# A change to a kernel

A Trainium2 kernel in Tile. Each change is traced through the code before it is run; then its result is given, and at the end why.

## The inputs

From the reference program:

~~~python
D_MODEL = 1024
BATCH = 1
SEQ = 256
DEPTH = 2
N_MIXERS = 2
N_SSM_LAYERS = (DEPTH + 1) // 2
N_ATTN_LAYERS = DEPTH // 2
SSM_WIDTH = D_MODEL
SSM_GROUP = 16
SSM_GROUPS = SSM_WIDTH // SSM_GROUP
SSM_STATE = 64
DT_MIN = 1e-3
DT_MAX = 1e-1
HEAD_DIM = 128
N_HEADS = D_MODEL // HEAD_DIM
ATTN_WIDTH = N_HEADS * HEAD_DIM
ROT_DIM = HEAD_DIM // 4
ROPE_THETA = 500000.0
MOBA_BLOCK = 256
MOBA_TOPK = 3
Q_CHUNK = 128
NORM_EPS = 1e-6
CHUNK = 64
SUB_CHUNK = 16
POOL_WIDTH = 512
POOL_GROUPS = 4
POOL_WINDOWS = (2, 4, 8, 16)
POOL_GROUP_DIM = POOL_WIDTH // POOL_GROUPS
HGRN_HEADS = 4
HGRN_EXPAND = 128
HGRN_HEAD_DIM = 128
HGRN_FORGET = HGRN_HEADS * HGRN_EXPAND
HGRN_INPUT = HGRN_HEADS * HGRN_HEAD_DIM
N_BRANCHES = 2
D_IN = POOL_WIDTH + 2 * HGRN_FORGET + 2 * HGRN_INPUT + N_BRANCHES * D_MODEL
D_FF = 2816
EPS = 1e-6
_drawn_inputs = setup_inputs
def setup_inputs(seed=0):
    out = dict(first_inputs(seed))
    for name, value in second_inputs(seed + 1).items():
        if name != "x":
            out[name + "_2"] = value
    return out
def setup_inputs(seed=0):
    import zlib
    import numpy as np
    out = dict(_drawn_inputs(seed))
    spreads = {}
    factors = {'norm_g': 5.89,
     'ssm_a_re': 8.0,
     'ssm_b_re': 3.524,
     'ssm_b_im': 3.595,
     'ssm_c_re': 3.57,
     'ssm_c_im': 3.528,
     'ssm_b_glu': 8.0,
     'attn_q_gain': 8.0,
     'attn_k_gain': 8.0,
     'lb_logits_2': 183.042,
     'hgrn_norm_2': 192.795,
     'ffn1_norm_2': 8.0,
     'ffn1_w_gate_2': 3.776,
     'ffn1_w_up_2': 3.54,
     'ffn1_w_down_2': 3.532,
     'mix_norm_2': 32.544,
     'pool_scale_2': 64.0,
     'ffn2_norm_2': 8.0,
     'ffn2_w_gate_2': 3.787,
     'ffn2_w_up_2': 3.546,
     'ffn2_w_down_2': 3.543}
    for name, (base, spread) in spreads.items():
        noise = np.random.default_rng([zlib.crc32(name.encode()), seed]).standard_normal(out[name].shape)
        drawn = base * np.exp(spread * noise) if base else spread * noise
        out[name] = __import__('jax').numpy.asarray(drawn.astype(out[name].dtype))
    for name, factor in factors.items():
        out[name] = (out[name] * factor).astype(out[name].dtype)
    return out
~~~

## The kernel

This version passes the check below. Parts that the changes do not touch are left out, as marked.

~~~python
from contextlib import ExitStack, contextmanager
from itertools import zip_longest
import numpy as np
import concourse.bass as bass
import concourse.tile as tile
from concourse import mybir
F32 = mybir.dt.float32
F32R = mybir.dt.float32r
I32 = mybir.dt.int32
U8 = mybir.dt.uint8
AF = mybir.ActivationFunctionType
ALU = mybir.AluOpType
AX = mybir.AxisListType
PSUM = bass.MemoryType.PSUM
P = 128
T = 256
D = 1024
KC = D // P
# ... lines 19 to 22 left out
class Core:
    def __init__(self, tc, ctx):
        self.tc = tc
        self.nc = tc.nc
        self.const = ctx.enter_context(tc.tile_pool(name="const", bufs=1))
        self.wp = ctx.enter_context(tc.tile_pool(name="wp", bufs=4))
        self.ap = ctx.enter_context(tc.tile_pool(name="ap", bufs=1))
        self.ps = ctx.enter_context(tc.tile_pool(name="ps", bufs=4, space=PSUM))
        self.n = 0
    def name(self, s):
        self.n += 1
        return f"{s}_{self.n}"
    @contextmanager
    def after(self, *ins):
        with ExitStack() as st:
            for i in ins:
                st.enter_context(self.tc.issue_after(i.ins))
            yield
    def c(self, shape, name, dtype=F32):
        return self.const.tile(shape, dtype, tag=name, name=name)
    def e(self, shape, name, dtype=F32):
        return self.ap.tile(shape, dtype, tag="e", name=self.name(name), bufs=8)
    def f(self, shape, name, dtype=F32):
        return self.ap.tile(shape, dtype, tag="f", name=self.name(name), bufs=5)
    def big(self, shape, name, dtype=F32):
        return self.ap.tile(shape, dtype, tag="big", name=self.name(name), bufs=1)
    def s(self, shape, name, bufs=4):
        return self.ap.tile(shape, F32, tag="s", name=self.name(name), bufs=8)
    def psum(self, tag, shape, name):
        return self.ps.tile(shape, F32, tag=tag, name=self.name(name), bufs=4)
    def raw(self, src, kc, cols):
        raw = self.wp.tile([P, kc, cols], F32, tag="raw", name=self.name("raw"), bufs=3)
# ... lines 55 to 62 stand in the diff
        nc.vector.tensor_tensor(lo, raw, hi.bitcast(F32), op=ALU.subtract)
        return hi, lo
    def mm3(self, out, w, x, start, stop):
        nc = self.nc
        (wh, wl), (xh, xl) = w, x
# ... lines 68 to 80 stand in the diff
        for m in range(2):
            for k in range(kc):
                self.mm3(acc[:, m], [a[:, k, m * P:(m + 1) * P] for a in x], [a[:, k] for a in w],
                         k == 0, k == kc - 1)
        return acc
    def split(self, hi, lo, x):
        self.nc.scalar.copy(hi, x)
        self.nc.vector.tensor_tensor(lo, x, hi.bitcast(F32), op=ALU.subtract)
    def split_scaled(self, hi, lo, x, g):
# ... lines 90 to 92 left out
    def rsqrt(self, x, n):
# ... lines 94 to 96 left out
        nc.vector.tensor_scalar(y.bitcast(I32), x.bitcast(I32), -0.5, 1597463007.0, op0=ALU.mult, op1=ALU.add)
        for _ in range(3):
            nc.vector.tensor_tensor(a, x, y, op=ALU.mult)
            nc.vector.scalar_tensor_tensor(a, a, -0.5, y, op0=ALU.mult, op1=ALU.mult)
            nc.vector.scalar_tensor_tensor(y, a, 1.5, y, op0=ALU.add, op1=ALU.mult)
        return y
    def col_stats(self, sq, blocks, n):
        nc = self.nc
        st = self.psum("acc", [P, blocks, 2], "st")
        for b in range(blocks):
            nc.tensor.matmul(st[:, b], sq[:, b * P:(b + 1) * P], self.ones[:, 0:2], start=True, stop=True)
        x = self.s([P, blocks], "ms")
        nc.vector.tensor_scalar(x, st[:, :, 0], 1.0 / n, EPS, op0=ALU.mult, op1=ALU.add)
        return self.rsqrt(x, blocks)
    def rows(self, col, blocks):
        ps = self.psum("acc", [P, blocks * P], "row")
        for b in range(blocks):
            self.nc.tensor.matmul(ps[:, b * P:(b + 1) * P], col[:, b:b + 1].broadcast_to([P, P]), self.ident,
                                  start=True, stop=True)
        return ps
# ... lines 117 to 126 left out
    def rstd(self, sq, half=False):
        col = self.col_stats(sq, 2, D)
        ps = self.rows(col, 2)
        r = self.ap.tile([P, T], F32, tag="rstd", name=self.name("rstd"), bufs=2)
        self.nc.vector.tensor_copy(r, ps)
        if half:
            r2 = self.ap.tile([P, T], F32, tag="rstd", name=self.name("rstd2"), bufs=2)
            self.nc.scalar.mul(r2, ps, 0.5)
            return col, r, r2
        return col, r
# ... lines 137 to 144 left out
def ffn(K, h, g, w_gate, w_up, w_down):
# ... lines 146 to 149 left out
    acc = [K.psum("acc", [P, 2, T], "acc") for _ in range(3)]
    hid = []
    R = None
    def down(j, mp, w, first, last):
        for m in range(2):
            for k in range(2):
                c0 = (2 * mp + m) * P
                K.mm3(acc[mp][:, m], [a[:, k, c0:c0 + P] for a in w], [hid[j][:, i, k] for i in range(2)],
                      first and m == 0 and k == 0, last and m == 1 and k == 1)
    for j in range(NP):
        wg = K.slab(w_gate[:, j * 256:(j + 1) * 256], KC, 256)
        pg = K.gemm(wg, xg, KC)
        if R is None:
            _, R, R05 = K.rstd(sq, True)
            acc.append(K.psum("acc", [P, 2, T], "acc"))
        wu = K.slab(w_up[:, j * 256:(j + 1) * 256], KC, 256)
        pu = K.gemm(wu, xg, KC)
        t = K.f([P, 2, T], "ft")
        nc.vector.tensor_tensor(t, pg, bc2(R), op=ALU.mult)
# ... lines 169 to 171 left out
        K.split(hh[:, 0], hh[:, 1], t)
        hid.append(hh)
        if 1 <= j <= NP - TAIL:
            w = K.slab(w_down[(j - 1) * 256:j * 256, :], 2, D)
            for mp in range(4):
                down(j - 1, mp, w, j == 1, False)
    w = [K.slab(w_down[j * 256:(j + 1) * 256, :], 2, D) for j in range(NP - TAIL, NP)]
    for mp in range(4):
        for i, j in enumerate(range(NP - TAIL, NP)):
            down(j, mp, w[i], False, j == NP - 1)
        t = K.f([P, 2, T], "ft")
        nc.vector.tensor_tensor(t, acc[mp], bc2(R05), op=ALU.mult)
        nc.vector.tensor_add(h[:, 2 * mp:2 * mp + 2], h[:, 2 * mp:2 * mp + 2], t)
G = 64
NS = 64
CH = 16
# ... lines 188 to 194 stand in the diff
    def load():
        s = len(ws)
        ws.append(K.raw(w_in[:, s * 256:(s + 1) * 256], KC, 256))
# ... lines 198 to 208 stand in the diff
    raw = K.e([P, 2, 2, NPR, CH], "bc")
    for i, b in enumerate((b_re, b_im)):
        nc.sync.dma_start(raw[:, 0, i], b.rearrange("(q g) p c -> (g p) q c", g=2))
    load()
    cin = K.e([P, 2, KC, 2, NS], "cin")
    for i, c in enumerate((c_re, c_im)):
        nc.sync.dma_start(cin[:, i, :, 0], c.rearrange("(m g) c p -> (g c) m p", m=KC))
    load()
    dsk = K.s([P, KC], "dsk")
    nc.gpsimd.dma_start(dsk, d_skip.rearrange("(m c) -> c m", c=P))
    bx = [K.e([P, 2, 8, L, 2 * CH], "bx") for _ in range(4)]
# ... lines 220 to 231 stand in the diff
        nc.tensor.transpose(pt[:, i], prm[:, i], K.ident[:NPR, :NPR])
    h = K.h
    for k in range(0, KC, 2):
        tp = K.psum("acc" if k < 4 else "ps", [P, 2, 2, P], "xp")
        for i in range(2):
            for tt in range(2):
                nc.tensor.transpose(tp[:, i, tt], xt[tt][:, (k + i) * P:(k + i + 1) * P], K.ident)
        nc.scalar.copy(h[:, k:k + 2], tp.rearrange("p i t c -> p i (t c)"))
    xg = K.e([P, KC, T], "xg")
    for k in range(KC):
        nc.scalar.activation(xg[:, k], h[:, k], AF.Copy, scale=gcol[:, 0, k:k + 1])
    sq = []
    for k in range(0, KC, 4):
        s4 = K.f([P, 4, T], "sq")
        for i in (0, 2):
            nc.scalar.square(s4[:, i:i + 2], h[:, k + i:k + i + 2])
            sq.append(s4[:, i:i + 2])
    def proj(s):
        w = ws[s]
        acc = K.psum("ps", [P, 2, T], "g")
        for m in range(2):
            for k in range(KC):
                nc.tensor.matmul(acc[:, m], w[:, k, m * P:(m + 1) * P], xg[:, k], start=k == 0, stop=k == KC - 1)
        return acc
    us = [proj(0)]
    pr = K.f([P, 24, NPR], "pr")
    n = [0]
    def new():
        n[0] += 1
# ... lines 261 to 267 stand in the diff
    def tt(out, a, b, op=ALU.mult):
        V.tensor_tensor(out, a, b, op=op)
    def ts(out, a, s1, s2, op0=ALU.mult, op1=ALU.add):
        V.tensor_scalar(out, a, s1, s2, op0=op0, op1=op1)
    def stt(out, a, s, b, op0=ALU.mult, op1=ALU.add):
        V.scalar_tensor_tensor(out, a, s, b, op0=op0, op1=op1)
    def horner(out, v, coef):
        V.tensor_scalar(out, v, coef[-1], None, op0=ALU.mult)
        for c in coef[-2::-1]:
            yield
            stt(out, out, c, v, ALU.add, ALU.mult)
    def expm1(v, two):
        ts(v, v, 88.0, -87.0, ALU.min, ALU.max)
        yield
        ts(t0, v, 1.4426950408889634, MAGIC)
        yield
        V.tensor_scalar(t0, t0, -MAGIC, None, op0=ALU.add)
        yield
        stt(t1, t0, -0.693359375, v)
        yield
        stt(t1, t0, 2.12194440054690583e-4, t1)
        yield
        yield from horner(em, t1, [1.0, 1 / 2, 1 / 6, 1 / 24, 1 / 120, 1 / 720, 1 / 5040, 1 / 40320])
        ts(two.bitcast(I32), t0, 127.0, 8388608.0, ALU.add, ALU.mult)
    def powers():
        V.tensor_copy(pr[:, 0:3], pt)
        yield
        yield from expm1(dt, t2)
        yield
        stt(dt, em, 1.0, t2, ALU.add, ALU.mult)
        yield
        tt(mag, lr, dt)
        tt(th, li, dt)
        yield
        yield from expm1(mag, t2)
        yield
        stt(mag, em, 1.0, t2, ALU.add, ALU.mult)
        tt(em, em, t2)
        ts(t0, th, 0.15915494309189535, MAGIC)
        yield
        stt(em, t2, -1.0, em, ALU.add, ALU.add)
        V.tensor_scalar(t0, t0, -MAGIC, None, op0=ALU.add)
        yield
        stt(r, t0, -6.28125, th)
        yield
        stt(r, t0, -0.0019350051879882812, r)
        yield
        stt(r, t0, -3.0199159819842837e-07, r)
        yield
        V.tensor_scalar(r, r, 0.5, None, op0=ALU.mult)
        yield
        tt(t0, r, r)
        yield
        fact = [float(np.prod(np.arange(1.0, i + 1))) for i in range(16)]
        for _ in zip_longest(horner(t1, t0, [(-1.0) ** i / fact[2 * i + 1] for i in range(1, 7)]),
                             horner(t2, t0, [(-1.0) ** i / fact[2 * i] for i in range(1, 7)])):
            yield
        yield
        stt(sn, t1, 1.0, r, ALU.add, ALU.mult)
        ts(t2, t2, 1.0, 2.0, ALU.add, ALU.mult)
        yield
        tt(t1, t2, sn)
        tt(t2, sn, sn)
        tt(den, lr, lr)
        tt(ai, t1, mag)
        stt(cm, t2, -2.0, mag, ALU.mult, ALU.mult)
        tt(t0, li, li)
        tt(ar, mag, cm, ALU.add)
        tt(nr, em, cm, ALU.add)
        tt(den, den, t0, ALU.add)
        tt(t2, ai, li)
        V.reciprocal(den, den)
        tt(t1, nr, lr)
        tt(t0, ai, lr)
        tt(t1, t1, t2, ALU.add)
        tt(t2, nr, li)
        tt(fr, t1, den)
# ... lines 345 to 361 stand in the diff
        yield
        V.tensor_add(sq[2], sq[2], sq[3])
        yield
        V.tensor_add(sq[0], sq[0], sq[2])
        yield
        V.tensor_add(sq[0][:, 0], sq[0][:, 0], sq[0][:, 1])
        yield
        st = K.psum("acc", [P, 2, 2], "st")
        for i in range(2):
            nc.tensor.matmul(st[:, i], sq[0][:, 0, i * P:(i + 1) * P], K.ones[:, 0:2], start=True, stop=True)
        ms = K.s([P, 2], "ms")
        V.tensor_scalar(ms, st[:, :, 0], 1.0 / D, EPS, op0=ALU.mult, op1=ALU.add)
        yield
        y, a = K.s([P, 2], "rs"), K.s([P, 2], "ra")
        V.tensor_scalar(y.bitcast(I32), ms.bitcast(I32), -0.5, 1597463007.0, op0=ALU.mult, op1=ALU.add)
        yield
        for _ in range(3):
            tt(a, ms, y)
            yield
            stt(a, a, -0.5, y, ALU.mult, ALU.mult)
# ... lines 382 to 391 stand in the diff
    nm = norm()
    for _ in pw:
# ... lines 394 to 423 stand in the diff
    def evac_u(s):
# ... lines 425 to 471 stand in the diff
        br, bi = (c[:, None, :, :].broadcast_to([P, n, 2, w]) for c in (a[:, 0:2], a[:, 2:4]))
# ... lines 473 to 545 stand in the diff
            for q in range(4):
                dst, src = y[32 * q:32 * q + 32, 2 * b:2 * b + 2, t], yy[32 * t:32 * t + 32, :, q]
# ... lines 548 to 604 stand in the diff
    V = K.nc.vector
    gb = K.s([P, 2, RH], "gb")
    K.nc.gpsimd.dma_start(gb, gain[0:2 * RH].rearrange("(o a c) -> o a c", o=1, a=2).broadcast_to([P, 2, RH]))
    col = K.c([P, 1], name + "c")
    K.nc.gpsimd.dma_start(col, gain.rearrange("(p o) -> p o", o=1))
    V.memset(col[0:2 * RH], 1.0)
    tab = K.c([P, 2, 2, 2, RH], name + "t")
    for cs in range(2):
        for half in range(2):
            V.tensor_tensor(tab[:, cs, half], cos_sin[:, cs], gb[:, half][:, None, :].broadcast_to([P, 2, RH]), op=ALU.mult)
    return tab, col
def attention(K, h, g, w_in, q_rope, k_rope, w_out):
    nc = K.nc
    V = nc.vector
    xg = K.normed(h, g)
    sq = K.squares(h)
    qk = K.big([P, 2, 2, D], "qk")
# ... lines 622 to 626 left out
    R = None
    for which, (dst, (tab, gcol)) in enumerate(((qT, q_rope), (kT, k_rope))):
        ss = K.s([P, 2, H], "ss")
        for s in range(4):
            w = K.slab(w_in[:, which * D + s * 256:which * D + (s + 1) * 256], KC, 256)
            acc = K.gemm_tok(w, xg, KC)
            if R is None:
                col, R = K.rstd(sq)
            x = qk[:, which, :, s * 256:(s + 1) * 256]
            for tt in range(2):
                nc.scalar.activation(x[:, tt], acc[:, tt], AF.Copy, scale=col[:, tt:tt + 1])
            t = K.f([P, 2, 256], "sq")
            V.tensor_tensor(t, x, x, op=ALU.mult)
            V.tensor_reduce(ss[:, :, 2 * s:2 * s + 2], t.rearrange("p t (h d) -> p t h d", h=2), axis=AX.X, op=ALU.add)
        ms = K.s([P, 2 * H], "ms")
        V.tensor_scalar(ms, ss.rearrange("p t h -> p (t h)"), 1.0 / P, EPS, op0=ALU.mult, op1=ALU.add)
        rs = K.rsqrt(ms, 2 * H)
# ... lines 644 to 651 left out
        m = [K.f([P, 2, H, RH], "m") for _ in range(4)]
        V.tensor_tensor(m[0], x1, tb(0, 0), op=ALU.mult)
        V.tensor_tensor(m[1], x2, tb(1, 1), op=ALU.mult)
        V.tensor_tensor(m[2], x2, tb(0, 1), op=ALU.mult)
        V.tensor_tensor(m[3], x1, tb(1, 0), op=ALU.mult)
        V.tensor_tensor(x1, m[0], m[1], op=ALU.subtract)
        V.tensor_tensor(x2, m[2], m[3], op=ALU.add)
        for hh in range(0, H, 2):
            tp = K.psum("acc", [P, 2, 2, P], "tp")
            for i in range(2):
                for tt in range(2):
                    nc.tensor.transpose(tp[:, i, tt], x[:, tt, (hh + i) * P:(hh + i + 1) * P], K.ident)
            nc.scalar.activation(dst[:, hh:hh + 2], tp.rearrange("p i t c -> p i (t c)"), AF.Copy, scale=gcol)
    for s in range(4):
        w = K.slab(w_in[:, 2 * D + s * 256:2 * D + (s + 1) * 256], KC, 256)
        acc = K.gemm_tok(w, xg, KC)
        for tt in range(2):
            nc.scalar.activation(v[:, tt, s * 256:(s + 1) * 256], acc[:, tt], AF.Copy, scale=col[:, tt:tt + 1])
    scale = float(P) ** -0.5
    pts = []
    for hd in range(H):
        sp = K.psum("acc", [P, 3 * P], "sp")
# ... lines 674 to 676 left out
        V.tensor_tensor(p, sp, causal, op=ALU.add)
# ... lines 678 to 682 left out
        nc.scalar.activation(p[:, 0:P], p[:, 0:P], AF.Exp, bias=mx[:, 0:1], scale=scale, accum_out=su[:, 0:1])
        nc.scalar.activation(p[:, P:3 * P], p[:, P:3 * P], AF.Exp, bias=mx[:, 1:2], scale=scale, accum_out=su[:, 1:2])
# ... lines 685 to 687 left out
        tp = K.psum("acc", [P, 3 * P], "ptp")
        for i in range(3):
            nc.tensor.transpose(tp[:, i * P:(i + 1) * P], p[:, i * P:(i + 1) * P], K.ident)
        pt = K.f([P, 3 * P], "pt")
        nc.scalar.copy(pt, tp)
        if hd % 2 == 0:
            ops = K.psum("acc", [P, 2, T], "ops")
# ... lines 695 to 697 left out
        if i == 1:
            nc.scalar.copy(kT[:, hd - 1:hd + 1], ops)
    for s in range(4):
        w = K.slab(w_in[:, 3 * D + s * 256:3 * D + (s + 1) * 256], KC, 256)
        acc = K.gemm(w, xg, KC)
        zz = z[:, 2 * s:2 * s + 2]
        V.tensor_tensor(zz, acc, bc2(R), op=ALU.mult)
    nc.scalar.activation(z, z, AF.Silu)
    ohi, olo = K.e([P, H, T], "ohi", F32R), K.e([P, H, T], "olo", F32R)
    for s in range(4):
        sl = slice(2 * s, 2 * s + 2)
        V.tensor_tensor(z[:, sl], z[:, sl], kT[:, sl], op=ALU.mult)
        K.split(ohi[:, sl], olo[:, sl], z[:, sl])
    for s in range(4):
        w = K.slab(w_out[:, s * 256:(s + 1) * 256], KC, 256)
        acc = K.gemm(w, (ohi, olo), KC)
        sl = slice(2 * s, 2 * s + 2)
        V.tensor_tensor(h[:, sl], acc, h[:, sl], op=ALU.add)
HH = 4
WINDOWS = (2, 4, 8, 16)
PAD = 16
def lower_bounds(K, logits):
    nc = K.nc
    V = nc.vector
# ... lines 722 to 737 left out
    V.tensor_scalar(omb, omb, 0.0, None, op0=ALU.max)
# ... lines 739 to 742 left out
        V.tensor_scalar(z, x, 0.0, LARGE, op0=ALU.is_le, op1=ALU.mult)
        V.tensor_add(out[:, i], t, z)
    return [None, out]
def hgrn_pair(K, hp, q, k, b, v, at):
    nc = K.nc
    V = nc.vector
    qv, kv, bv = (x[:, 2 * hp:2 * hp + 2].rearrange("p h t -> p (h t)") for x in (q, k, b))
    def halves(x, s):
        return x.rearrange("p (n a s) -> p n a s", a=2, s=s)
    def diag(pt, masks, lhs=None):
        ps = K.psum("acc", [P, 2, 2, P], "lv")
# ... lines 754 to 764 left out
    for n, s in enumerate((1, 2, 4, 8, 16, 32)):
        E = K.f([P, 2 * T], "E")
# ... lines 767 to 790 left out
    ps = diag(E, None)
    for i in range(2):
        nc.scalar.copy(atd[i][0:64, :, 64:P], ps[0:64, i, :, 64:P])
    ps = K.psum("acc", [P, 2, P], "cr")
# ... lines 795 to 803 left out
def hybrid(K, h, g, w_in, pool_w, pool_scale, lb, hgrn_norm, w_pool, w_hgrn, w_out):
    nc = K.nc
    V = nc.vector
# ... lines 807 to 809 left out
    at = work[:, 0:HH * 3 * P].rearrange("p (h t) -> p h t", h=HH)
# ... lines 811 to 822 left out
    R = None
    def proj(col):
        return K.gemm(K.slab(w_in[:, col:col + 256], KC, 256), xg, KC)
    for s in range(2):
        acc = proj(512 + 256 * s)
        if R is None:
            col, R = K.rstd(sq)
        qs = q[:, 2 * s:2 * s + 2]
        V.tensor_tensor(qs, acc, bc2(R), op=ALU.mult)
        nc.scalar.activation(qs, qs, AF.Silu)
    for s in range(2):
        acc = proj(1024 + 256 * s)
        sl = slice(2 * s, 2 * s + 2)
        z, l1 = K.f([P, 2, T], "fz"), K.f([P, 2, T], "l1")
        V.tensor_tensor(z, acc, bc2(R), op=ALU.mult)
        nc.scalar.activation(l1, z, AF.Abs)
        nc.scalar.activation(l1, l1, AF.Exp, scale=-1.0)
        nc.scalar.activation(l1, l1, AF.Ln, bias=1.0)
# ... lines 841 to 859 left out
        acc = K.gemm_tok(K.slab(w_in[:, 1536 + 256 * s:1792 + 256 * s], KC, 256), xg, KC)
# ... lines 861 to 864 left out
    for hp in range(2):
# ... lines 866 to 872 left out
        rp = K.rows(rs, 4)
        sl = slice(2 * hp, 2 * hp + 2)
        V.tensor_tensor(osb[:, sl].rearrange("p h t -> p (h t)"), osb[:, sl].rearrange("p h t -> p (h t)"), rp, op=ALU.mult)
    u = K.e([P, 4, PAD + T], "up")
    nc.gpsimd.memset(u[:, :, 0:PAD], 0.0)
    for s in range(2):
        acc = proj(256 * s)
        V.tensor_tensor(u[:, 2 * s:2 * s + 2, PAD:], acc, bc2(R), op=ALU.mult)
    for s in range(2):
        acc = proj(2048 + 256 * s)
        V.tensor_tensor(og[:, 2 * s:2 * s + 2], acc, bc2(R), op=ALU.mult)
    gt = K.big([P, 2, KC, T], "gt")
    for s in range(8):
        acc = proj(2560 + 256 * s)
        V.tensor_tensor(gt[:, s // 4, 2 * (s % 4):2 * (s % 4) + 2], acc, bc2(R), op=ALU.mult)
    nc.scalar.activation(og, og, AF.Silu)
    for hp in range(2):
        sl = slice(2 * hp, 2 * hp + 2)
        V.tensor_tensor(osb[:, sl], osb[:, sl], og[:, sl], op=ALU.mult)
        K.split(hn[:, 0, sl], hn[:, 1, sl], osb[:, sl])
# ... lines 893 to 895 left out
    for i, w in enumerate(WINDOWS):
        nxt = K.e([P, 4, PAD + T], "ws")
        sh = w // 2
        n = PAD - w + 1
        V.tensor_add(nxt[:, i:, w - 1:], prev[:, i:, w - 1:], prev[:, i:, w - 1 - sh:PAD + T - sh])
        V.scalar_tensor_tensor(dd[:, i], nxt[:, i, PAD:], 1.0 / w, u[:, i, PAD:], op0=ALU.mult, op1=ALU.subtract)
        t = K.s([P, PAD], "pe")
        V.tensor_tensor(t, nxt[:, i, PAD:2 * PAD], K.inv[:, i], op=ALU.mult)
        V.tensor_tensor(dd[:, i, 0:PAD], t, u[:, i, PAD:2 * PAD], op=ALU.subtract)
        prev = nxt
    for i in range(0, 4, 2):
        pp = K.psum("acc", [P, 2, T], "pp")
# ... lines 908 to 911 left out
    nc.scalar.activation(gt[:, 0], gt[:, 0], AF.Sigmoid)
    nc.scalar.activation(gt[:, 1], gt[:, 1], AF.Sigmoid)
    mhi, mlo = K.e([P, KC, T], "mhi", F32R), K.e([P, KC, T], "mlo", F32R)
    for s in range(2):
        wa = K.slab(w_pool[:, s * 512:(s + 1) * 512], 4, 512)
        wb = K.slab(w_hgrn[:, s * 512:(s + 1) * 512], 4, 512)
        for i in range(2):
            pa = K.gemm(wa, [pl[:, j] for j in range(2)], 4, 256 * i)
            pb = K.gemm(wb, [hn[:, j] for j in range(2)], 4, 256 * i)
            sl = slice(4 * s + 2 * i, 4 * s + 2 * i + 2)
# ... lines 922 to 924 left out
            K.split(mhi[:, sl], mlo[:, sl], gt[:, 0, sl])
    for s in range(4):
        acc = K.gemm(K.slab(w_out[:, s * 256:(s + 1) * 256], KC, 256), (mhi, mlo), KC)
        sl = slice(2 * s, 2 * s + 2)
        V.tensor_tensor(h[:, sl], acc, h[:, sl], op=ALU.add)
def load_x(K, x):
    nc = K.nc
    h = K.h
    xt = [K.f([P, D], "xt") for _ in range(2)]
    for tt in range(2):
        nc.sync.dma_start(xt[tt], x[tt * P:(tt + 1) * P])
    for k in range(0, KC, 2):
        tp = K.psum("acc", [P, 2, 2, P], "xp")
        for i in range(2):
            for tt in range(2):
                nc.tensor.transpose(tp[:, i, tt], xt[tt][:, (k + i) * P:(k + i + 1) * P], K.ident)
        nc.vector.tensor_copy(h[:, k:k + 2], tp.rearrange("p i t c -> p i (t c)"))
    return h
def store(K, h, g, out, norm=True):
    nc = K.nc
    if norm:
        sq = K.squares(h)
        col = K.col_stats(sq, 2, D)
# ... lines 948 to 950 left out
    else:
        xg = h
        col = K.s([P, 2], "col")
        nc.vector.memset(col, 1.0)
    ot = [K.f([P, D], "ot") for _ in range(2)]
    for k in range(0, KC, 4):
        for tt in range(2):
            tp = K.psum("acc", [P, 4, P], "op")
            for i in range(4):
                nc.tensor.transpose(tp[:, i], xg[:, k + i, tt * P:(tt + 1) * P], K.ident)
            nc.vector.tensor_scalar(ot[tt][:, k * P:(k + 4) * P], tp.rearrange("p i c -> p (i c)"), col[:, tt:tt + 1],
                                    None, op0=ALU.mult)
            nc.sync.dma_start(out[tt * P:(tt + 1) * P, k * P:(k + 4) * P], ot[tt][:, k * P:(k + 4) * P])
def constants():
# ... lines 965 to 967 left out
    for n in range(6):
        s = 1 << n
        first = (p // s) % 2 == 0
        masks[:, n + 1] = first[:, None] & ~first[None, :] & (p[:, None] // (2 * s) == p[None, :] // (2 * s))
# ... lines 972 to 983 left out
ROWS = {"ssm_b_glu": 8, "ffn1_norm_2": 16, "mix_norm_2": 16, "ffn2_norm_2": 16, "pool_scale_2": 8, "hgrn_norm_2": 8,
        "final_norm_2": 8}
def body(tc, I, out, ctx, only=None):
    K = Core(tc, ctx)
    nc = K.nc
    K.causal = I["k_causal"]
    K.ident = K.c([P, P], "ident")
    nc.sync.dma_start(K.ident, I["k_ident"])
    K.h = h = K.c([P, KC, T], "h")
    K.ones = K.c([P, 2], "ones")
    nc.vector.memset(K.ones, 1.0)
# ... lines 995 to 1016 stand in the diff
        K.inv = K.c([P, 4, PAD], "inv")
        for t, name in ((mf, "masks"), (K.rope, "rope"), (K.inv, "inv")):
            nc.gpsimd.dma_start(t, I["k_" + name])
        nc.gpsimd.tensor_copy(K.masks, mf)
        K.lbs = lower_bounds(K, I["lb_logits_2"])
        K.qr = rope_tables(K, K.rope, I["attn_q_gain"][0], "qr")
        K.kr = rope_tables(K, K.rope, I["attn_k_gain"][0], "kr")
    def at(name, l, n):
        return col[name][:, l * n:(l + 1) * n]
# ... lines 1026 to 1044 stand in the diff
        if on(f"ffn1_{l}"):
            ffn(K, h, at("ffn1_norm_2", l, 8), I["ffn1_w_gate_2"][l], I["ffn1_w_up_2"][l], I["ffn1_w_down_2"][l])
        if on(f"mix_{l}"):
            hybrid(K, h, at("mix_norm_2", l, 8), I["w_in_2"][l], I["pool_w_2"][l], at("pool_scale_2", l, 4), K.lbs[l],
                   at("hgrn_norm_2", l, 4), I["w_pool_proj_2"][l], I["w_hgrn_proj_2"][l], I["w_out_2"][l])
        if on(f"ffn2_{l}"):
            ffn(K, h, at("ffn2_norm_2", l, 8), I["ffn2_w_gate_2"][l], I["ffn2_w_up_2"][l], I["ffn2_w_down_2"][l])
    store(K, h, col["final_norm_2"], out[0], only is None)
def kernel(**inputs):
    import concourse.bacc as bacc
    from concourse.bass_utils import run_bass_kernel_spmd
# ... lines 1056 to 1066 left out
~~~

## The check

Each version is built for the chip and then run in the instruction-level simulator with its race detector on. The run must end, and the outputs must be finite and agree with the reference within bounds. A version can fail by a data race, a semaphore race, a deadlock, NaN or inf, wrong values, a read of memory that it has not written, or a refusal by the build. The simulator fills memory that was never written with NaN and refuses most reads of bytes that still belong to an earlier tile. Tile gives a tile its slot at its first write; tiles of one tag take their slots in the order in which the code first writes them, while other ready work may be reordered; a deadlock over slots is found when the kernel is built.

## Change 1, to the kernel above

~~~diff
--- before.py
+++ after.py
@@ -55,8 +55,9 @@
         self.nc.sync.dma_start(raw, src.rearrange("(c p) n -> p c n", p=P))
         return raw
     def slab(self, src, kc, cols):
+        return self.halves(self.raw(src, kc, cols), kc, cols)
+    def halves(self, raw, kc, cols):
         nc = self.nc
-        raw = self.raw(src, kc, cols)
         hi = self.wp.tile([P, kc, cols], F32R, tag="whi", name=self.name("whi"))
         lo = self.wp.tile([P, kc, cols], F32R, tag="wlo", name=self.name("wlo"))
         nc.scalar.copy(hi, raw)
@@ -68,13 +69,14 @@
         nc.tensor.matmul(out, wh, xh, start=start, stop=False)
         nc.tensor.matmul(out, wh, xl, start=False, stop=False)
         nc.tensor.matmul(out, wl, xh, start=False, stop=stop)
-    def gemm(self, w, x, kc, col=0):
+    def gemm(self, w, x, kc, col=0, late=0):
         acc = self.psum("ps", [P, 2, T], "g")
-        for m in range(2):
-            c0 = col + m * P
-            for k in range(kc):
-                self.mm3(acc[:, m], [a[:, k, c0:c0 + P] for a in w], [a[:, k] for a in x],
-                         k == 0, k == kc - 1)
+        for ks in ([range(kc)] if not late else [range(kc - late), range(kc - late, kc)]):
+            for m in range(2):
+                c0 = col + m * P
+                for k in ks:
+                    self.mm3(acc[:, m], [a[:, k, c0:c0 + P] for a in w], [a[:, k] for a in x],
+                             k == 0 and (m == 0 or not late), k == kc - 1 and (m == 1 or not late))
         return acc
     def gemm_tok(self, w, x, kc):
         acc = self.psum("ps", [P, 2, 256], "gt")
@@ -188,7 +190,7 @@
 L = 4
 J = T // L
 NPR = G // 2
-def ssm(K, x, g, w_in, a_re, a_im, log_dt, b_re, b_im, c_re, c_im, d_skip, w_glu, rest, b_glu, w_out):
+def ssm(K, x, g, w_in, a_re, a_im, log_dt, b_re, b_im, c_re, c_im, d_skip, w_glu, rest0, rest1, rest2, w_out):
     nc = K.nc
     V = nc.vector
     ws = []
@@ -198,11 +200,11 @@
     xt = [K.f([P, D], "xt") for _ in range(2)]
     prm = K.f([NPR, 3, P], "prm")
     ldt = K.s([NPR, 2], "ldt")
+    nc.scalar.dma_start(ldt, log_dt.rearrange("(q g) -> q g", g=2))
+    nc.sync.dma_start(xt[0], x[0:P])
     nc.scalar.dma_start(prm[:, 0], a_re.rearrange("(q g) p -> q (g p)", g=2))
-    nc.sync.dma_start(xt[0], x[0:P])
+    nc.sync.dma_start(xt[1], x[P:T])
     nc.scalar.dma_start(prm[:, 1], a_im.rearrange("(q g) p -> q (g p)", g=2))
-    nc.sync.dma_start(xt[1], x[P:T])
-    nc.scalar.dma_start(ldt, log_dt.rearrange("(q g) -> q g", g=2))
     gcol = K.c([P, 2, KC], "norm_g")
     nc.scalar.dma_start(gcol, g.rearrange("l (m p) -> p l m", p=P))
     load()
@@ -220,12 +222,18 @@
     for i in range(4):
         nc.gpsimd.memset(bx[i], 0.0)
     nc.gpsimd.tensor_copy(cin[:, :, :, 1], cin[:, :, :, 0])
-    cx = K.e([P, 2, NPR, 2 * CH], "cx")
-    nc.gpsimd.memset(cx, 0.0)
-    cp = [[K.wp.tile([P, 16, L, 2 * CH], F32, tag="wlo", name=K.name("cp")) for _ in range(2)] for _ in range(2)]
-    for i in range(2):
-        for hf in range(2):
-            nc.gpsimd.memset(cp[i][hf], 0.0)
+    cxs = K.e([P, 4, 2, 8, 2 * CH], "cx")
+    nc.gpsimd.memset(cxs, 0.0)
+    cx = [cxs[:, b, :, :, None] for b in range(4)]
+    bps = [K.wp.tile([P, 2, 2, NPR, CH], F32, tag="wlo", name=K.name("bp")) for _ in range(2)]
+    bp = [bps[t // 2][:, t % 2] for t in range(L)]
+    S = K.big([P, J + 1, 2, NPR], "S")
+    nc.gpsimd.memset(S[:, 0], 0.0)
+    rowsin = rest0()
+    cp = []
+    for b in range(4):
+        cp.append(K.wp.tile([P, 2, 8, L, 2 * CH], F32, tag="wlo", name=K.name("cp")))
+        nc.gpsimd.memset(cp[b], 0.0)
     V.tensor_copy(prm[:, 2].rearrange("q (g p) -> q g p", g=2), ldt[:, :, None].broadcast_to([NPR, 2, NS]))
     pt = K.psum("acc", [P, 3, NPR], "pt")
     for i in range(3):
@@ -261,7 +269,7 @@
         return pr[:, n[0] - 1]
     lr, li, dt = new(), new(), new()
     t0, t1, t2, mag, em, th, r, sn, cm = (new() for _ in range(9))
-    ar, ai, fr, fi, nr, den = (new() for _ in range(6))
+    ar, ai, fr, fi, nr, den, nai1 = (new() for _ in range(7))
     MAGIC = 12582912.0
     apow = [K.ap.tile([P, 4, NPR], F32, tag="apow", name=K.name("apow"), bufs=4) for _ in range(4)]
     stat = []
@@ -345,17 +353,22 @@
         tt(t0, t0, t2, ALU.subtract)
         yield
         tt(fi, t0, den)
+        V.tensor_scalar(nai1, ai, -1.0, None, op0=ALU.mult)
     def squarings():
         wr, wi = ar, ai
         for i in range(4):
             pw = apow[i]
             tt(t0, wr, wr)
             tt(t1, wi, wi)
+            yield
             tt(pw[:, 3], wr, wi)
+            yield
             tt(pw[:, 0], t0, t1, ALU.subtract)
             V.tensor_scalar(pw[:, 3], pw[:, 3], 2.0, None, op0=ALU.mult)
+            yield
             V.tensor_copy(pw[:, 1], pw[:, 0])
             V.tensor_scalar(pw[:, 2], pw[:, 3], -1.0, None, op0=ALU.mult)
+            yield
             wr, wi = pw[:, 0], pw[:, 3]
     def norm():
         V.tensor_add(sq[0], sq[0], sq[1])
@@ -382,10 +395,14 @@
             yield
             stt(y, a, 1.5, y, ALU.add, ALU.mult)
             yield
-        rp = K.rows(y, 2)
-        R = K.ap.tile([P, T], F32, tag="rstd", name=K.name("rstd"), bufs=2)
-        V.tensor_copy(R, rp)
-        stat.append(R)
+        stat.append(y)
+    def next_norm():
+        rp = K.rows(stat[0], 2)
+        def evac():
+            R = K.ap.tile([P, T], F32, tag="rstd", name=K.name("rstd"), bufs=2)
+            V.tensor_copy(R, rp)
+            return R
+        return evac
     pw = powers()
     for _ in range(34):
         next(pw)
@@ -394,30 +411,40 @@
         next(nm, None)
     for _ in nm:
         pass
-    R = stat[0]
-    for i in range(2):
-        for m0 in range(0, KC, 4):
-            ct = K.psum("acc", [P, 4, P], "ct")
-            for m in range(4):
-                nc.tensor.transpose(ct[:, m], cin[:, i, m0 + m], K.ident)
-            for gg in range(2):
-                s = slice(gg * NS, (gg + 1) * NS)
-                nc.scalar.copy(raw[s, 1, i, 4 * m0:4 * m0 + 16],
-                               ct[s].rearrange("p m (q g c) -> p (m q) g c", g=2, c=CH)[:, :, gg])
+    def turn(i, m0):
+        ct = K.psum("acc", [P, 4, P], "ct")
+        for m in range(4):
+            nc.tensor.transpose(ct[:, m], cin[:, i, m0 + m], K.ident)
+        for gg in range(2):
+            s = slice(gg * NS, (gg + 1) * NS)
+            nc.scalar.mul(raw[s, 1, i, 4 * m0:4 * m0 + 16],
+                          ct[s].rearrange("p m (q g c) -> p (m q) g c", g=2, c=CH)[:, :, gg], 1.0 - 2.0 * i)
+    def run(gen):
+        for _ in gen:
+            pass
     def cmul(out, v, zr, zi):
         m1, m2 = K.f([P, 2, NPR, CH], "m1"), K.f([P, 2, NPR, CH], "m2")
         br, bi = (c[:, None, :, None].broadcast_to([P, 2, NPR, CH]) for c in (zr, zi))
         V.tensor_tensor(m1, v, br, op=ALU.mult)
+        yield
         V.tensor_tensor(m2, v, bi, op=ALU.mult)
+        yield
         V.tensor_tensor(out[:, 0], m1[:, 0], m2[:, 1], op=ALU.subtract)
+        yield
         V.tensor_tensor(out[:, 1], m1[:, 1], m2[:, 0], op=ALU.add)
-    bp = K.big([P, 2, L, NPR, CH], "bp")
-    def spread(t):
-        for i in range(2):
-            for q8 in range(4):
-                for gg in range(2):
-                    s = slice(gg * NS, (gg + 1) * NS)
-                    nc.scalar.copy(bx[q8][s, i, :, t, gg * CH:(gg + 1) * CH], bp[s, i, t, q8 * 8:q8 * 8 + 8])
+    def spread(dst, t, src, banks=range(4)):
+        for b in banks:
+            for gg in range(2):
+                s = slice(gg * NS, (gg + 1) * NS)
+                d = dst[b][s, :, :, t, gg * CH:(gg + 1) * CH]
+                nc.scalar.copy(d, src[s, :, b * 8:b * 8 + 8])
+    def weave(gen, fill, n=1):
+        for _ in gen:
+            for _ in range(n):
+                next(fill, None)
+            yield
+        for _ in range(n):
+            next(fill, None)
     def perm(ap):
         return ap.rearrange("p (j t) -> p t j", t=L)
     u2 = K.e([P, KC, 4, J], "u2")
@@ -425,47 +452,22 @@
         u = K.f([P, 2, L, J], "u")
         for m in range(2):
             V.tensor_tensor(u[:, m], perm(us[s][:, m]), perm(R), op=ALU.mult)
+        return u
+    def shuffle_u(s, u):
         for t in range(L):
             for q in range(4):
                 src, dst = u[32 * q:32 * q + 32, :, t], u2[32 * t:32 * t + 32, 2 * s:2 * s + 2, q]
-                if t == q or s == 3 and (t + q) % 2:
+                if t == q:
                     nc.scalar.copy(dst, src)
                 else:
                     nc.sync.dma_start(dst, src)
-    cmul(bp[:, :, 3], raw[:, 0], fr, fi)
-    squarings()
-    spread(3)
-    evac_u(0)
-    load()
-    us.append(proj(1))
-    cmul(bp[:, :, 2], bp[:, :, 3], ar, ai)
-    spread(2)
-    us.append(proj(2))
-    evac_u(1)
-    load()
-    cmul(bp[:, :, 1], bp[:, :, 2], ar, ai)
-    spread(1)
-    us.append(proj(3))
-    evac_u(2)
-    load()
-    cmul(bp[:, :, 0], bp[:, :, 1], ar, ai)
-    spread(0)
-    vt = [[K.wp.tile([P, 16, P], F32, tag="whi", name=K.name("vt")) for _ in range(2)] for _ in range(2)]
-    for m in range(KC):
-        if m == 2:
-            evac_u(3)
-            load()
+    vt = [K.wp.tile([P, 2, 8, P], F32, tag="whi", name=K.name("vt")) for _ in range(4)]
+    def turn_b(m):
         for i in range(2):
             vp = K.psum("acc", [P, 4, P], "vp")
             for q in range(4):
                 nc.tensor.transpose(vp[:, q], bx[m // 2][:, i, 4 * (m % 2) + q].rearrange("p t c -> p (t c)"), K.ident)
-            nc.scalar.copy(vt[i][m // 4][:, 4 * (m % 4):4 * (m % 4) + 4], vp)
-    for i in range(2):
-        for gg in range(2):
-            s = slice(gg * NS, (gg + 1) * NS)
-            nc.scalar.mul(cx[s, i, :, gg * CH:(gg + 1) * CH], raw[s, 1, i], 1.0 - 2.0 * i)
-    S = K.big([P, J + 1, 2, NPR], "S")
-    nc.gpsimd.memset(S[:, 0], 0.0)
+            nc.scalar.copy(vt[m // 2][:, i, 4 * (m % 2):4 * (m % 2) + 4], vp)
     def step(out, a, v, add):
         n, w = v.shape[1], v.shape[3]
         m1, m2 = (K.f([P, n, 2, w], "m") if n > 1 else K.s([P, n, 2, w], "m") for _ in range(2))
@@ -473,73 +475,67 @@
         V.tensor_tensor(m1, v, br, op=ALU.mult)
         V.tensor_tensor(m2, v[:, :, ::-1], bi, op=ALU.mult)
         V.tensor_add(m1, m1, add)
+        yield
         V.tensor_add(out, m1, m2)
-    cur, nxt = raw[:, 1], raw[:, 0]
-    for m in range(KC):
+        yield
+    def drive(m):
         vps = K.psum("acc", [P, 4, 2, J], "vps")
         for q in range(4):
             for i in range(2):
-                nc.tensor.matmul(vps[:, q, i], vt[i][m // 4][:, 4 * (m % 4) + q], u2[:, m, q], start=True, stop=True)
+                nc.tensor.matmul(vps[:, q, i], vt[m // 2][:, i, 4 * (m % 2) + q], u2[:, m, q], start=True, stop=True)
         for i in range(2):
             nc.scalar.copy(S[:, 1:, i, 4 * m:4 * m + 4].rearrange("p j q -> p q j"), vps[:, :, i])
-        if m % 2 == 0:
-            t = m // 2
-            cmul(nxt, cur, ar, ai)
-            for i in range(2):
-                for hf in range(2):
-                    for gg in range(2):
-                        s = slice(gg * NS, (gg + 1) * NS)
-                        nc.scalar.mul(cp[i][hf][s, :, t, gg * CH:(gg + 1) * CH], nxt[s, i, hf * 16:hf * 16 + 16],
-                                      1.0 - 2.0 * i)
-            cur, nxt = nxt, cur
-        else:
-            ps = slice(4 * m - 4, 4 * m + 4)
-            a4, a8 = apow[1][:, :, ps], apow[2][:, :, ps]
-            step(S[:, 2::2, :, ps], a4, S[:, 1::2, :, ps], S[:, 2::2, :, ps])
-            step(S[:, 4::4, :, ps], a8, S[:, 2::4, :, ps], S[:, 4::4, :, ps])
-    ks = []
-    for hf in range(2):
+    def pre4(b):
+        ps = slice(8 * b, 8 * b + 8)
+        return step(S[:, 2::2, :, ps], apow[1][:, :, ps], S[:, 1::2, :, ps], S[:, 2::2, :, ps])
+    def pre8(b):
+        ps = slice(8 * b, 8 * b + 8)
+        return step(S[:, 4::4, :, ps], apow[2][:, :, ps], S[:, 2::4, :, ps], S[:, 4::4, :, ps])
+    def chain():
+        for j in range(0, J, 4):
+            yield from step(S[:, j + 4:j + 5], apow[3], S[:, j:j + 1], S[:, j + 4:j + 5])
+    def post8(b):
+        ps = slice(8 * b, 8 * b + 8)
+        return step(S[:, 2:J:4, :, ps], apow[2][:, :, ps], S[:, 0:J:4, :, ps], S[:, 2:J:4, :, ps])
+    def post4(b):
+        ps = slice(8 * b, 8 * b + 8)
+        return step(S[:, 1:J:2, :, ps], apow[1][:, :, ps], S[:, 0:J:2, :, ps], S[:, 1:J:2, :, ps])
+    def kernels(hf):
         kps = K.psum("acc", [P, 4, L, 2 * CH], "kps")
         for m in range(4 * hf, 4 * hf + 4):
             for q in range(4):
                 for i in range(2):
-                    nc.tensor.matmul(kps[32 * q:32 * q + 32, m % 4], cx[:, i, 4 * m + q], bx[m // 2][:, i, 4 * (m % 2) + q],
+                    b, qq = m // 2, 4 * (m % 2) + q
+                    nc.tensor.matmul(kps[32 * q:32 * q + 32, m % 4], cx[b][:, i, qq, 0], bx[b][:, i, qq],
                                      start=i == 0, stop=i == 1)
         k = K.f([P, 4, 7, 2 * CH], "ks")
         nc.gpsimd.memset(k[:, :, 4:7], 0.0)
         nc.scalar.copy(k[:, :, 0:3], kps[:, :, 0:3])
+        return k, kps
+    def skip(hf):
+        k, kps = ks[hf]
         for m in range(4):
             V.scalar_tensor_tensor(k[:, m, 3], K.eye32, dsk[:, 4 * hf + m:4 * hf + m + 1], kps[:, m, 3],
                                    op0=ALU.mult, op1=ALU.add)
-        ks.append(k)
-    for j in range(0, J, 4):
-        step(S[:, j + 4:j + 5], apow[3], S[:, j:j + 1], S[:, j + 4:j + 5])
-    tz = [K.e([P, 4, 4, L, 2 * CH], "tz") for _ in range(2)]
-    for m in range(KC):
+            yield
+    def toeplitz(m):
         tp = K.psum("acc", [P, L, P], "tp")
-        kf = ks[m // 4][:, m % 4].rearrange("p a c -> p (a c)")
+        kf = ks[m // 4][0][:, m % 4].rearrange("p a c -> p (a c)")
         for t in range(L):
             nc.tensor.transpose(tp[:, t], kf[:, 32 * (3 - t):32 * (3 - t) + P], K.ident)
         nc.scalar.copy(tz[m // 4][:, m % 4].rearrange("p q t c -> p t q c"), tp.rearrange("p t (q c) -> p t q c", q=4))
-    yps = [K.psum("acc", [P, 8, J], "yps") for _ in range(4)]
-    for b in range(4):
+    def within(b):
+        yp = K.psum("acc", [P, 8, J], "yps")
         for q in range(8):
             m = 2 * b + q // 4
-            nc.tensor.matmul(yps[b][:, q], tz[m // 4][:, m % 4, q % 4], u2[:, m, q % 4], start=q == 0, stop=False)
-    y = K.e([P, KC, L, J], "y")
-    z = K.e([P, KC, L, J], "z")
-    def post(b):
-        ps = slice(8 * b, 8 * b + 8)
-        a4, a8 = apow[1][:, :, ps], apow[2][:, :, ps]
-        step(S[:, 2:J:4, :, ps], a8, S[:, 0:J:4, :, ps], S[:, 2:J:4, :, ps])
-        step(S[:, 1:J:2, :, ps], a4, S[:, 0:J:2, :, ps], S[:, 1:J:2, :, ps])
+            nc.tensor.matmul(yp[:, q], tz[m // 4][:, m % 4, q % 4], u2[:, m, q % 4], start=q == 0, stop=False)
+        return yp
     def read(b):
         for q in range(8):
             for i in range(2):
-                pr = 8 * b + q
-                nc.tensor.matmul(yps[b][:, q], cp[i][pr // 16][:, pr % 16], S[:, 0:J, i, pr],
+                nc.tensor.matmul(yps[b][:, q], cp[b][:, i, q], S[:, 0:J, i, 8 * b + q],
                                  start=False, stop=q == 7 and i == 1)
-    def leave(b):
+    def leave(b, last):
         yy = K.f([P, 2, 4, J], "yy")
         nc.scalar.activation(yy, yps[b].rearrange("p (m q) j -> p m q j", m=2), AF.Gelu_apprx_tanh)
         for t in range(L):
@@ -548,57 +544,144 @@
                 if t == q:
                     nc.scalar.copy(dst, src)
                 elif (t + q) % 2:
-                    V.tensor_copy(dst, src)
+                    if last:
+                        V.tensor_copy(dst, src)
+                    else:
+                        nc.sync.dma_start(dst, src)
+                elif last:
+                    nc.sync.dma_start(dst, src)
                 else:
-                    nc.sync.dma_start(dst, src)
+                    nc.scalar.copy(dst, src)
     def parts(b):
         s = slice(2 * b, 2 * b + 2)
         K.split(yhi[:, s], ylo[:, s], yf[:, s])
+    def gate(s):
+        for m in range(2):
+            V.tensor_tensor(z[:, 2 * (s - 4) + m], perm(gacc[s][:, m]), perm(R), op=ALU.mult)
+            yield
+    def glu_raw(s):
+        w = w_glu if s < 4 else w_out
+        return K.raw(w[:, s % 4 * 256:(s % 4 + 1) * 256], KC, 256)
+    def glu_halves(s):
+        return K.halves(wr[s], KC, 256)
+    load()
+    us.append(proj(1))
+    rows = next_norm()
+    for i in range(2):
+        for m0 in (0, 4):
+            turn(i, m0)
+    us.append(proj(2))
+    us.append(proj(3))
+    run(cmul(bp[3], raw[:, 0], fr, fi))
+    R = rows()
+    load()
+    u = [evac_u(0), evac_u(1)]
+    spread(bx, 3, bp[3])
+    shuffle_u(0, u[0])
+    shuffle_u(1, u[1])
+    sqs = squarings()
+    run(weave(cmul(bp[2], bp[3], ar, ai), sqs, 3))
+    spread(bx, 2, bp[2])
+    run(weave(cmul(bp[1], bp[2], ar, ai), sqs, 3))
+    spread(bx, 1, bp[1])
+    shuffle_u(2, evac_u(2))
+    load()
+    run(weave(cmul(bp[0], bp[1], ar, ai), sqs, 3))
+    run(sqs)
+    cur, nxt = raw[:, 1], raw[:, 0]
+    u3 = evac_u(3)
+    load()
+    run(cmul(nxt, cur, ar, nai1))
+    p4 = [pre4(b) for b in range(4)]
+    p8 = [pre8(b) for b in range(4)]
+    spread(bx, 0, bp[0], (0,))
+    for b in range(4):
+        turn_b(2 * b)
+        turn_b(2 * b + 1)
+        if b < 3:
+            spread(bx, 0, bp[0], (b + 1,))
+        if b == 1:
+            shuffle_u(3, u3)
+        drive(2 * b)
+        drive(2 * b + 1)
+        run(weave(p4[b], p8[b - 1]) if b else p4[b])
+    run(p8[3])
+    spread(cx, 0, cur)
+    ks = [kernels(hf) for hf in range(2)]
+    b_glu = rest1(rowsin)
+    spread(cp, 0, nxt)
+    gacc = {4: proj(4)}
+    z = K.e([P, KC, L, J], "z")
+    tz = [K.e([P, 4, 4, L, 2 * CH], "tz") for _ in range(2)]
+    ch = chain()
+    run(weave(skip(0), ch))
+    run(weave(skip(1), ch))
+    load()
+    for t in range(1, 4):
+        cur, nxt = nxt, cur
+        run(weave(cmul(nxt, cur, ar, nai1), ch))
+        for m in range(3 * t - 3, min(3 * t, KC)):
+            toeplitz(m)
+        spread(cp, t, nxt)
+    gacc[5] = proj(5)
+    run(weave(gate(4), ch))
+    run(ch)
+    wr = [glu_raw(0)]
+    yps = [within(b) for b in range(4)]
+    gacc[6] = proj(6)
+    wr.append(glu_raw(1))
+    y = K.e([P, KC, L, J], "y")
     yf = y.rearrange("p m t j -> p m (t j)")
     zf = z.rearrange("p m t j -> p m (t j)")
     yhi, ylo = K.e([P, KC, T], "yhi", F32R), K.e([P, KC, T], "ylo", F32R)
-    gacc = {4: proj(4)}
-    post(0)
-    post(1)
+    q8 = [post8(b) for b in range(4)]
+    q4 = [post4(b) for b in range(4)]
+    run(weave(q8[0], gate(5)))
+    run(weave(q4[0], q8[1]))
     read(0)
-    leave(0)
+    leave(0, False)
+    run(weave(q4[1], q8[2]))
     read(1)
-    leave(1)
-    post(2)
+    leave(1, False)
+    gacc[7] = proj(7)
+    wr.append(glu_raw(2))
+    run(weave(q4[2], q8[3]))
+    run(gate(6))
+    read(2)
+    leave(2, False)
+    run(q4[3])
     parts(0)
-    read(2)
-    leave(2)
-    post(3)
     parts(1)
+    run(gate(7))
     read(3)
-    leave(3)
+    leave(3, True)
     parts(2)
-    load()
-    for s in range(4, 8):
-        acc = gacc[4] if s == 4 else proj(s)
-        for m in range(2):
-            V.tensor_tensor(z[:, 2 * (s - 4) + m], perm(acc[:, m]), perm(R), op=ALU.mult)
+    ww = [glu_halves(0)]
     parts(3)
+    ohi, olo = K.e([P, KC, T], "ohi", F32R), K.e([P, KC, T], "olo", F32R)
+    ww.append(glu_halves(1))
     nc.scalar.activation(z, z, AF.Silu)
-    yield gcol
-    b_glu = b_glu()
-    ohi, olo = K.e([P, KC, T], "ohi", F32R), K.e([P, KC, T], "olo", F32R)
-    for s in range(4):
-        w = K.slab(w_glu[:, s * 256:(s + 1) * 256], KC, 256)
-        acc = K.gemm(w, (yhi, ylo), KC)
-        t = K.f([P, 2, T], "gl")
-        for m in range(2):
-            nc.scalar.activation(t[:, m], acc[:, m], AF.Sigmoid, bias=b_glu[:, 2 * s + m:2 * s + m + 1])
-        ms = slice(2 * s, 2 * s + 2)
-        V.tensor_tensor(t, t, yf[:, ms], op=ALU.mult)
-        V.tensor_tensor(t, t, zf[:, ms], op=ALU.mult)
-        K.split(ohi[:, ms], olo[:, ms], t)
-    for s in range(4):
-        w = K.slab(w_out[:, s * 256:(s + 1) * 256], KC, 256)
-        acc = K.gemm(w, (ohi, olo), KC)
-        for m in range(2):
-            hv = h[:, 2 * s + m].rearrange("p (j t) -> p j t", t=L)
-            V.tensor_tensor(hv, acc[:, m].rearrange("p (t j) -> p j t", t=L), hv, op=ALU.add)
+    for s in range(8):
+        acc = K.gemm(ww[s], (yhi, ylo) if s < 4 else (ohi, olo), KC, late=2)
+        if s < 5:
+            wr.append(glu_raw(s + 3))
+        if s < 6:
+            ww.append(glu_halves(s + 2))
+        if s == 4:
+            rest2()
+        ms = slice(2 * s % 8, 2 * s % 8 + 2)
+        if s < 4:
+            t = K.f([P, 2, T], "gl")
+            for m in range(2):
+                nc.scalar.activation(t[:, m], acc[:, m], AF.Sigmoid, bias=b_glu[:, 2 * s + m:2 * s + m + 1])
+            V.tensor_tensor(t, t, yf[:, ms], op=ALU.mult)
+            V.tensor_tensor(t, t, zf[:, ms], op=ALU.mult)
+            K.split(ohi[:, ms], olo[:, ms], t)
+        else:
+            for m in range(2):
+                hv = h[:, 2 * (s - 4) + m].rearrange("p (j t) -> p j t", t=L)
+                V.tensor_tensor(hv, acc[:, m].rearrange("p (t j) -> p j t", t=L), hv, op=ALU.add)
+    return gcol
 H = 8
 RH = 16
 def rope_tables(K, cos_sin, gain, name):
@@ -995,22 +1078,27 @@
     K.eye32 = K.c([P, 32], "eye32")
     nc.gpsimd.dma_start(K.eye32, I["k_eye32"])
     col = {}
-    def rest():
+    def rest0():
         n = sum(ROWS.values())
-        rows = K.f([n, P], "rows")
+        rows = K.c([n, P], "rowsin")
         at = 0
         for name, m in ROWS.items():
             src = I[name].rearrange("l (m p) -> (l m) p", p=P) if len(I[name].shape) == 2 else I[name].rearrange("(m p) -> m p", p=P)
             nc.gpsimd.dma_start(rows[at:at + m], src)
             at += m
-        ps = K.psum("acc", [P, n], "rows")
-        nc.tensor.transpose(ps, rows, K.ident[:n, :n])
+        return rows
+    def rest1(rows):
+        n = sum(ROWS.values())
+        ps = K.psum("ps", [P, n], "rows")
+        K.nc.tensor.transpose(ps, rows, K.ident[:n, :n])
         cols = K.c([P, n], "cols")
         nc.vector.tensor_copy(cols, ps)
         at = 0
         for name, m in ROWS.items():
             col[name] = cols[:, at:at + m]
             at += m
+        return col["ssm_b_glu"]
+    def rest2():
         K.masks = K.c([P, 7, P], "masks", U8)
         mf = K.f([P, 7, P], "mf")
         K.rope = K.c([P, 2, 2, 16], "rope")
@@ -1026,19 +1114,16 @@
     def on(name):
         return only is None or only == name
     if on("ssm"):
-        first = ssm(K, I["x"][0], I["norm_g"], *[I["ssm_" + k][0] for k in
-                    ("w_in", "a_re", "a_im", "log_dt", "b_re", "b_im", "c_re", "c_im", "d", "w_glu")], rest,
-                    lambda: col["ssm_b_glu"], I["ssm_w_out"][0])
         with tc.manual_schedule():
-            norm_g = next(first)
-            rest()
-        for _ in first:
-            pass
+            norm_g = ssm(K, I["x"][0], I["norm_g"], *[I["ssm_" + k][0] for k in
+                    ("w_in", "a_re", "a_im", "log_dt", "b_re", "b_im", "c_re", "c_im", "d", "w_glu")], rest0, rest1, rest2,
+                         I["ssm_w_out"][0])
     else:
         load_x(K, I["x"][0])
         norm_g = K.c([P, 2, KC], "norm_g")
         nc.scalar.dma_start(norm_g, I["norm_g"].rearrange("l (m p) -> p l m", p=P))
-        rest()
+        rest1(rest0())
+        rest2()
     if on("attn"):
         attention(K, h, norm_g[:, 1], I["attn_w_in"][0], K.qr, K.kr, I["attn_w_out"][0])
     for l in range(2):
~~~

### Trace

1. Hunks in order.
- `slab` is split into `raw` plus `halves`; tags `raw` (3 slots), `whi` and `wlo` (4 each).
- `gemm` gains `late`, which changes the k/m order and the start/stop flags in one bank.
- `ssm` takes `rest0, rest1, rest2`. The small parameter DMAs are reordered.
- `cx` becomes four views of one `e` tile. `bp` moves from `big` to two `wlo` tiles. `S` (`big`) is cleared early. `cp` stays four `wlo` tiles cleared on gpsimd, but is regrouped, one per bank.
- `nai1` is a new slice of `pr`. `squarings` becomes a generator. The row broadcast moves from `norm` to `next_norm`.
- `turn` negates the imaginary half. `cmul`, `step`, `gate` and `skip` become generators. `spread` serves bx, cx and cp.
- `vt` is regrouped (4 in `whi`). `drive`, `pre`, `post`, `toeplitz`, `within`, `read` and `leave` are rearranged.
- The main sequence is rewritten. `rest` is split in three, and all of `ssm` stands under `manual_schedule`.

2. Does `gemm(late=2)` accumulate correctly? acc is [P,2,256] fp32, 2048 bytes, one bank. Order: m=0 k=0..5, m=1 k=0..5, m=0 k=6,7, m=1 k=6,7. Start is set only at m=0,k=0, and `mm3` passes it to its first matmul only. That clears the bits of the whole bank. The first write of m=1 finds its bits clear and overwrites. Later writes add. Stop comes only at m=1,k=7, and the Trainium skill's PSUM page says that flag has no effect on hardware. The values are right.

3. DMA reorder and `pr`: the destinations `ldt`, `xt`, `prm` are disjoint. `new()` is called 3+9+7 = 19 times against 24 slices. `nai1` is written at the end of `powers`; `for _ in pw` should exhaust that generator, and its last neighbours are partly unshown. It is read only in later `cmul` calls. Nothing fails there.

4. Tag `wlo`, where use has grown: who takes its four slots? The tiles are `bps[0]` (bp[0], bp[1]), `bps[1]` (bp[2], bp[3]), cp[0..3], and later the `lo` tiles of `halves`. Each of the first six is 2048 fp32 = 8 KiB per partition, so size is no issue. Six tiles share four slots, so the order of first writes decides.

5. First writes by hand. `bps = [K.wp.tile(... tag="wlo" ...)]` only creates the tiles, and `bp = [bps[t // 2][:, t % 2] ...]` only makes views. No memset of either follows. Next stands:
`cp.append(K.wp.tile(... tag="wlo" ...))` and `nc.gpsimd.memset(cp[b], 0.0)`.
- b=0: cp[0] takes a slot, 3 free.
- b=1: cp[1], 2 free.
- b=2: cp[2], 1 free.
- b=3: cp[3], 0 free.
A slot is given at the first write, so the earlier `tile()` calls for `bps` reserve nothing.

6. When is `bps` first written? The transposes, `proj(0)`, `powers` and `norm` come first, and none of them names `bp`. The first writer is `run(cmul(bp[3], raw[:, 0], fr, fi))`, at `V.tensor_tensor(out[:, 0], m1[:, 0], m2[:, 1], op=ALU.subtract)`. It is the fifth `wlo` tile and needs one of the four `cp` tiles to be released.

7. Can a `cp` tile be released before that? Its accessors are the memset, `spread(cp, t, nxt)` for t=0..3, and in `read`:
`nc.tensor.matmul(yps[b][:, q], cp[b][:, i, q], S[:, 0:J, i, 8 * b + q], ...)`.
The release follows all of them. For b=0 the read needs S[:, 0:J] after `drive`, which reads `vt`, which `turn_b` transposes from `bx`, which `spread(bx, 3, bp[3])` fills from `bp[3]`. So cp[0] is released only after `bp[3]` has been written, and `bp[3]` cannot be written until some cp is released. For b=1..3 the chain is the same.

8. Might reordering rescue this? Tiles of one tag are first written in the order the code gives, and all of this code now also stands in `with tc.manual_schedule():`. The memsets of `cp` stand before `cmul(bp[3])`. Gpsimd's memsets depend on no `bp` data and do not wait behind it. In the old code `bp` was a `big` tile and the four `cp` filled `wlo` exactly, so no fifth request arose before their release. The cycle is closed in the new code.

9. Tag `big`: `S` is now the only such tile in `ssm`, at 65*2*32*4 = 16640 bytes. No `bp` precedes it any more. This place is sound.

10. Tag `e`, 8 slots: raw, cin, bx ×4, cx, xg fill all eight. `u2` is first written in `shuffle_u(0)`, after the four `turn` calls have read `cin` for the last time. `tz` follows `kernels`, which ends bx and cx. z, y, yhi, ylo, ohi, olo then fit. No cycle.

11. Tag `f`, 5 slots. The tightest trip is b=1, `weave(p4[1], p8[0])`: pr plus four `m` tiles is 5, with `u3` read out by `shuffle_u(3, u3)` just before. During the weaves with `cmul`: pr, two `ks`, m1, m2, again 5. Both fit.

12. Tag `raw`, 3 slots: ws[3] follows `proj(0)`; ws[4], ws[5], ws[6] follow projs 1 to 3; ws[7] follows `proj(4)`. glu_raw(0), (1), (2) follow projs 5, 6, 7. In the last loop wr[3] needs wr[0], read already by `glu_halves(0)`. No cycle.

13. PSUM: `us` holds four `ps` slots at most, each released by its `evac_u`. `yps` holds all four `acc` slots, and projs 6 and 7 meanwhile use `ps`, as do the glu gemms later. The transpose in `rest1` uses `ps` too. Nothing circular.

14. Sign of the conjugated c: `turn` stores (cr, -ci), and multiplying by (ar, -ai) keeps the conjugate of c·a, so the old per-copy factor `1.0 - 2.0 * i` is absorbed. Values would be right if the program could be scheduled.

15. Weighing. The one fault found is the `wlo` slot cycle: four `cp` tiles take every slot by their memsets, `bps[1]` is the fifth to be written, and every `cp` release depends on it. It holds on every schedule and shows at scheduling time, before any value is computed. The forecast is a deadlock over slots found by the build.

Verdict before the run: it deadlocks (chance of passing: 5 in 100).

### Result

The version deadlocked.

~~~text
DeadlockException: Deadlock detected!
Tile bp_17_113 (needed by I-387, InstTensorTensor from kernel.py::432) is waiting for a slot of tag 'wlo' of pool 'wp' (bufs=4); all of that tag's slots are held by cp_19_124, cp_20_126, cp_21_128, cp_22_130.
If the tiles on a line above must be live at the same time, raise bufs= for their tag or give some of them another tag.
  line 1148, in kernel: with tile.TileContext(nc) as tc, ExitStack() as ctx:
~~~

## Trying a fix

Steps 5 to 7 found this: `bp_17_113` is `bps[1]`, refused at `cmul(bp[3], ...)` because `cp_19_124` to `cp_22_130` hold all four `wlo` slots. The repair must clear `cp` after the last read of `bp[0]`, which keeps `bufs=4` and the new layout.

~~~diff
--- before.py
+++ after.py
@@ -231,8 +231,4 @@
     nc.gpsimd.memset(S[:, 0], 0.0)
     rowsin = rest0()
-    cp = []
-    for b in range(4):
-        cp.append(K.wp.tile([P, 2, 8, L, 2 * CH], F32, tag="wlo", name=K.name("cp")))
-        nc.gpsimd.memset(cp[b], 0.0)
     V.tensor_copy(prm[:, 2].rearrange("q (g p) -> q g p", g=2), ldt[:, :, None].broadcast_to([NPR, 2, NS]))
     pt = K.psum("acc", [P, 3, NPR], "pt")
@@ -607,4 +603,8 @@
         run(weave(p4[b], p8[b - 1]) if b else p4[b])
     run(p8[3])
+    cp = []
+    for b in range(4):
+        cp.append(K.wp.tile([P, 2, 8, L, 2 * CH], F32, tag="wlo", name=K.name("cp")))
+        nc.gpsimd.memset(cp[b], 0.0)
     spread(cx, 0, cur)
     ks = [kernels(hf) for hf in range(2)]
~~~

The two `bps` tiles now take `wlo` slots first, and their last reader, `spread(bx, 0, bp[0], (b + 1,))` at b=2, precedes the four `cp` memsets. The `cp` tiles fill four slots and are released by `read` before `glu_halves(0)`. No space is added. The recounts of `e`, `f`, `raw` and PSUM close too; the remaining risk is a fault in the long rewrite that the deadlock hid, or in left-out lines. Chance of passing: 85 in 100.

The patched version passed the check.

The run confirms that the slot cycle was the fault and that both hunks together cure it; the patched version was not run on a chip. The cause's "must clear `cp` after the last read of `bp[0]`" is too strong. Beside the two `bps` tiles, two slots stay free, so two `cp` tiles may be cleared early. The patch gives up that early place in the code, and the rest of the change stays.

## Why change 1 failed

The deciding rule is one the check states: a tile takes its slot at its first write, and the writes of one tag follow the code. Creating `bps` and taking views of it therefore reserved nothing.

Before the change `bp` was a tile of tag `big`, so the four `cp` tiles filled `wlo` exactly and no fifth request came while they were live.

On a chip. The build stops while the instructions are being ordered, so no program exists and nothing reaches a chip.

The trace in hindsight. The forecast was right, and by the real cause. Steps 5 to 7 decided it, and they hold. Recounted: 2·2·32·16 = 2048 fp32, or 8 KiB; 65·2·32·4 = 16640 bytes; 3+9+7 = 19 slices of 24. Step 3 calls the lines next to the write of `nai1` partly unshown. That is false: the end of `powers` and the loop `for _ in pw` are printed, partly in the diff. Nothing in the verdict rested on it. The checks of tags `e`, `f`, `raw`, of PSUM, of the `gemm` flags and of the sign were not settled by this failure; the patched version keeps those lines and its pass supports them.

To carry over. When a tile moves into a shared tag, or a first write in that tag moves, list that tag's tiles by first write, not by `tile()` call, and count the early memsets. Then check that a holder can be released without the tile that waits.
